# RWKV products phase: per-tile sums of the first two modulation vectors alternate between two PSUM banks and are copied to SBUF as they are made

A Trainium2 kernel in raw Bass, reviewed for correctness before it was run.

## The reference

~~~python
import jax, jax.numpy as jnp
from jax import lax
import numpy as np
D_MODEL = 1024
BATCH = 1
SEQ = 512
DEPTH = 2
N_MIXERS = 2
RWKV_HEAD_SIZE = 64
RWKV_HEADS = D_MODEL // RWKV_HEAD_SIZE
DECAY_LORA = 64
AAA_LORA = 64
GATE_LORA = 160
GN_EPS = 64e-5
N_SHIFT_BRANCHES = 6
POOL_WINDOWS = (2, 4, 8, 16)
POOL_GROUPS = 4
POOL_GROUP_WIDTH = D_MODEL // POOL_GROUPS
PEER_HEADS = 8
N_KEYS = 128
N_EXPERTS = N_KEYS * N_KEYS
PEER_TOPK = 16
PEER_DK = 256
PEER_DK_HALF = PEER_DK // 2
PEER_BLOCK = 128
ALPHA = (2 * DEPTH) ** 0.25
BETA = (8 * DEPTH) ** -0.25
LN_EPS = 1e-5
N_MOD = 6
kernel_name = 'hybrid_rwkv7_pool_peer_deepnorm_adaln'
def layer_norm(x, g, b):
    xf = x.astype(jnp.float32)
    mu = jnp.mean(xf, axis=-1, keepdims=True)
    var = jnp.mean(jnp.square(xf - mu), axis=-1, keepdims=True)
    return ((xf - mu) * lax.rsqrt(var + LN_EPS)).astype(x.dtype) * g + b
def wkv7_scan(r, decay, k, v, a_vec, b_vec):
    B, S, H, N = r.shape
    def step(state, inp):
        r_t, w_t, k_t, v_t, a_t, b_t = inp
        sa = jnp.einsum('bhvk,bhk->bhv', state, a_t)
        state = (state * w_t[:, :, None, :] + sa[..., None] * b_t[:, :, None, :]
                 + v_t[..., None] * k_t[:, :, None, :])
        y = jnp.einsum('bhvk,bhk->bhv', state, r_t)
        return state, y
    xs = tuple(jnp.moveaxis(t, 1, 0) for t in (r, decay, k, v, a_vec, b_vec))
    s0 = jnp.zeros((B, H, N, N), jnp.float32)
    _, ys = lax.scan(step, s0, xs)
    return jnp.moveaxis(ys, 0, 1)
def rwkv7_time_mix(h, mu, w_rkv, w0, w1, w2, a0, a1, a2, g1, g2, k_k, k_a, r_k, lnx_g, lnx_b, w_o):
    B, S, D = h.shape
    H, N = RWKV_HEADS, RWKV_HEAD_SIZE
    f32 = jnp.float32
    xx = jnp.pad(h, ((0, 0), (1, 0), (0, 0)))[:, :-1] - h
    xs = h[None] + xx[None] * mu[:, None, None, :]
    r, k, v = jnp.einsum('nbsd,nde->nbse', xs[:3], w_rkv)
    w = -jax.nn.softplus(-(w0 + jnp.tanh(xs[3] @ w1) @ w2).astype(f32)) - 0.5
    decay = jnp.exp(-jnp.exp(w))
    a = jax.nn.sigmoid(a0 + (xs[4] @ a1) @ a2)
    g = jax.nn.sigmoid(xs[5] @ g1) @ g2
    kk = (k * k_k).astype(f32).reshape(B, S, H, N)
    kk = kk * lax.rsqrt(jnp.maximum(jnp.sum(kk * kk, axis=-1, keepdims=True), 1e-24))
    k = k * (1 + (a - 1) * k_a)
    rh, kh, vh, ah = (t.astype(f32).reshape(B, S, H, N) for t in (r, k, v, a))
    y = wkv7_scan(rh, decay.reshape(B, S, H, N), kh, vh, -kk, kk * ah)
    ym = jnp.mean(y, axis=-1, keepdims=True)
    yv = jnp.mean(jnp.square(y - ym), axis=-1, keepdims=True)
    y = ((y - ym) * lax.rsqrt(yv + GN_EPS)).reshape(B, S, D) * lnx_g + lnx_b
    bonus = jnp.sum(rh * kh * r_k, axis=-1, keepdims=True) * vh
    y = (y + bonus.reshape(B, S, D)).astype(h.dtype)
    return (y * g) @ w_o
def multiscale_pool_mix(h, w_in, w_grp, scale, w_out):
    B, S, D = h.shape
    z = (h @ w_in).astype(jnp.float32).reshape(B, S, POOL_GROUPS, POOL_GROUP_WIDTH)
    cs = jnp.cumsum(z, axis=1)
    t = jnp.arange(S)
    pooled = []
    for gi, win in enumerate(POOL_WINDOWS):
        cg = cs[:, :, gi]
        lag = jnp.pad(cg, ((0, 0), (win, 0), (0, 0)))[:, :S]
        cnt = jnp.minimum(t + 1, win).astype(jnp.float32)[None, :, None]
        pooled.append((cg - lag) / cnt)
    p = (jnp.stack(pooled, axis=2) - z).astype(h.dtype)
    y = jnp.einsum('bsgc,gce->bsge', p, w_grp).reshape(B, S, D) * scale
    return y @ w_out
def peer_ffn(h, w_q, keys, u_tab, v_tab):
    B, S, D = h.shape
    K = PEER_TOPK
    q = (h @ w_q).reshape(B, S, PEER_HEADS, 2, PEER_DK_HALF)
    s = jnp.einsum('bshpd,hpkd->bshpk', q, keys).astype(jnp.float32)
    s_top, i_top = lax.top_k(s, K)
    cand = (s_top[..., 0, :, None] + s_top[..., 1, None, :]).reshape(B, S, PEER_HEADS, K * K)
    cand_idx = (i_top[..., 0, :, None] * N_KEYS + i_top[..., 1, None, :]).reshape(B, S, PEER_HEADS, K * K)
    best, pos = lax.top_k(cand, K)
    idx = jnp.take_along_axis(cand_idx, pos, axis=-1)
    gate = jax.nn.softmax(best, axis=-1).astype(h.dtype)
    nb = B * (S // PEER_BLOCK)
    hb = h.reshape(nb, PEER_BLOCK, D)
    ib = idx.reshape(nb, PEER_BLOCK, PEER_HEADS, K)
    gb = gate.reshape(nb, PEER_BLOCK, PEER_HEADS, K)
    def block(args):
        hx, ix, gx = args
        u_sel = jnp.take(u_tab, ix, axis=0)
        act = jax.nn.gelu(jnp.einsum('thkd,td->thk', u_sel, hx), approximate=False)
        v_sel = jnp.take(v_tab, ix, axis=0)
        return jnp.einsum('thk,thkd->td', gx * act, v_sel)
    return lax.map(block, (hb, ib, gb)).reshape(B, S, D)
def _normal(key, shape, scale):
    return jax.random.normal(key, shape, jnp.float32) * scale
def setup_inputs(seed: int = 0) -> dict:
    key = jax.random.key(seed)
    ks = list(jax.random.split(key, 32))
    D = D_MODEL
    n_rwkv = (DEPTH + 1) // 2
    n_pool = DEPTH // 2
    H, N = RWKV_HEADS, RWKV_HEAD_SIZE
    return {
        'x': _normal(ks[0], (BATCH, SEQ, D), 1.0),
        'c': _normal(ks[1], (BATCH, D), 1.0),
        'ada_w': _normal(ks[2], (DEPTH, D, N_MOD * D), D ** -0.5),
        'ada_b': _normal(ks[3], (DEPTH, N_MOD * D), 0.02),
        'ln_g': 1.0 + _normal(ks[4], (DEPTH, 2, D), 0.05),
        'ln_b': _normal(ks[5], (DEPTH, 2, D), 0.02),
        'rw_mu': jax.random.uniform(ks[6], (n_rwkv, N_SHIFT_BRANCHES, D), jnp.float32),
        'rw_w_rkv': _normal(ks[7], (n_rwkv, 3, D, D), D ** -0.5),
        'rw_w0': jax.random.uniform(ks[8], (n_rwkv, D), jnp.float32, -6.0, -1.0),
        'rw_w1': _normal(ks[9], (n_rwkv, D, DECAY_LORA), 0.5 * D ** -0.5),
        'rw_w2': _normal(ks[10], (n_rwkv, DECAY_LORA, D), 0.5 * DECAY_LORA ** -0.5),
        'rw_a0': _normal(ks[11], (n_rwkv, D), 0.1),
        'rw_a1': _normal(ks[12], (n_rwkv, D, AAA_LORA), D ** -0.5),
        'rw_a2': _normal(ks[13], (n_rwkv, AAA_LORA, D), AAA_LORA ** -0.5),
        'rw_g1': _normal(ks[14], (n_rwkv, D, GATE_LORA), D ** -0.5),
        'rw_g2': _normal(ks[15], (n_rwkv, GATE_LORA, D), GATE_LORA ** -0.5),
        'rw_k_k': 0.85 + _normal(ks[16], (n_rwkv, D), 0.05),
        'rw_k_a': 1.0 + _normal(ks[17], (n_rwkv, D), 0.05),
        'rw_r_k': _normal(ks[18], (n_rwkv, H, N), 0.1),
        'rw_lnx_g': 1.0 + _normal(ks[19], (n_rwkv, D), 0.05),
        'rw_lnx_b': _normal(ks[20], (n_rwkv, D), 0.02),
        'rw_w_o': _normal(ks[21], (n_rwkv, D, D), BETA * D ** -0.5),
        'pl_w_in': _normal(ks[22], (n_pool, D, D), D ** -0.5),
        'pl_w_grp': _normal(ks[23], (n_pool, POOL_GROUPS, POOL_GROUP_WIDTH, POOL_GROUP_WIDTH), POOL_GROUP_WIDTH ** -0.5),
        'pl_scale': 1.0 + _normal(ks[24], (n_pool, D), 0.1),
        'pl_w_out': _normal(ks[25], (n_pool, D, D), BETA * D ** -0.5),
        'pe_w_q': _normal(ks[26], (DEPTH, D, PEER_HEADS * PEER_DK), D ** -0.5),
        'pe_keys': _normal(ks[27], (DEPTH, PEER_HEADS, 2, N_KEYS, PEER_DK_HALF), PEER_DK_HALF ** -0.5),
        'pe_u': _normal(ks[28], (DEPTH, N_EXPERTS, D), D ** -0.5),
        'pe_v': _normal(ks[29], (DEPTH, N_EXPERTS, D), BETA),
    }
def reference(x, c, ada_w, ada_b, ln_g, ln_b, rw_mu, rw_w_rkv, rw_w0, rw_w1, rw_w2, rw_a0, rw_a1, rw_a2,
              rw_g1, rw_g2, rw_k_k, rw_k_a, rw_r_k, rw_lnx_g, rw_lnx_b, rw_w_o,
              pl_w_in, pl_w_grp, pl_scale, pl_w_out, pe_w_q, pe_keys, pe_u, pe_v):
    B = x.shape[0]
    cond = jax.nn.silu(c)
    for i in range(DEPTH):
        mod = (cond @ ada_w[i] + ada_b[i]).reshape(B, N_MOD, D_MODEL)[:, :, None, :]
        shift1, scale1, gate1, shift2, scale2, gate2 = (mod[:, n] for n in range(N_MOD))
        j = i // N_MIXERS
        h = x * (1 + scale1) + shift1
        if i % N_MIXERS == 0:
            y = rwkv7_time_mix(h, rw_mu[j], rw_w_rkv[j], rw_w0[j], rw_w1[j], rw_w2[j], rw_a0[j], rw_a1[j],
                               rw_a2[j], rw_g1[j], rw_g2[j], rw_k_k[j], rw_k_a[j], rw_r_k[j],
                               rw_lnx_g[j], rw_lnx_b[j], rw_w_o[j])
        else:
            y = multiscale_pool_mix(h, pl_w_in[j], pl_w_grp[j], pl_scale[j], pl_w_out[j])
        x = layer_norm(ALPHA * x + gate1 * y, ln_g[i, 0], ln_b[i, 0])
        h = x * (1 + scale2) + shift2
        y = peer_ffn(h, pe_w_q[i], pe_keys[i], pe_u[i], pe_v[i])
        x = layer_norm(ALPHA * x + gate2 * y, ln_g[i, 1], ln_b[i, 1])
    return x
_drawn_inputs = setup_inputs
def setup_inputs(seed=0):
    import zlib
    import numpy as np
    out = dict(_drawn_inputs(seed))
    spreads = {}
    factors = {'rw_w1': 2.95, 'rw_w2': 3.056, 'rw_a0': 3.197, 'rw_lnx_g': 3.126, 'rw_lnx_b': 4.54}
    for name, (base, spread) in spreads.items():
        noise = np.random.default_rng([zlib.crc32(name.encode()), seed]).standard_normal(out[name].shape)
        drawn = base * np.exp(spread * noise) if base else spread * noise
        out[name] = __import__('jax').numpy.asarray(drawn.astype(out[name].dtype))
    for name, factor in factors.items():
        out[name] = (out[name] * factor).astype(out[name].dtype)
    return out
~~~

## The kernel before

This version failed with a data race:

~~~text
PsumBankConflict: PSUM bank conflict (core 0): PE WRITE(rwp_ps) and the earlier DVE READ(rwp_ps) both use PSUM bank 6, partitions 0-31, and nothing orders them: the earlier instruction is DVE instruction #23 and engine PE is only synchronized with DVE instructions through #22. Two engines may not access one 2048-byte PSUM bank within the same 32-partition quadrant at the same time, reads included and whether or not their bytes overlap (here partitions 0-127 on DVE and 0-127 on PE): the bank is one single-ported RAM per partition and the hardware does not arbitrate. On trn2 the NEFF runs to completion and NRT reports TRAINIUM_NC_ERROR_TYPE_PSUM_COLLISION (NRT_EXEC_COMPLETED_WITH_ERR, code 1004), a colliding read can return corrupted data and a colliding Activation or DVE write is mostly dropped; measured for every pairing of a PE write, an Activation read or write and a DVE read or write in one block, clean across quadrants and across banks. Order the two with a semaphore wait, or put them on different banks. (neuron-cc's scheduler fences such pairs, in a pass concourse does not run; Tile serializes the accesses to each PSUM bank.)
Prior Instruction I-354 : DVE TensorTensor wait:S[rwp_first_summed]>=1 out=[dt.float32@const_modT_52_set:[[96, 128], [8, 2]]] in=[dt.float32@rwp_ps_set+3152:[[4096, 128], [8, 2]], dt.float32@rwp_bias1_73_set:[[16, 128], [8, 2]]] op=AluOpType.add  update:S[rwp_shifts]++1
[cut]
~~~

Parts that the change does not touch are left out, as marked.

~~~python
from contextlib import ExitStack
import concourse.bass as bass
from concourse import mybir
F32 = mybir.dt.float32
F32R = mybir.dt.float32r
U32 = mybir.dt.uint32
ALU = mybir.AluOpType
ACT = mybir.ActivationFunctionType
AX = mybir.AxisListType
P = 128
HEAD = 64
TOPK = 16
POOL_WINDOWS = (2, 4, 8, 16)
DEPTH = 2
ALPHA = (2 * DEPTH) ** 0.25
LN_EPS = 1e-5
GN_EPS = 64e-5
N_MOD = 6
LOG_DECAY = -float(2.718281828459045 ** -0.5)
LOWEST = -3.0e38
class Chain:
    def __init__(self, eng, sem, per=0):
        self.eng, self.sem, self.per, self.base, self.n, self.turn = eng, sem, per, 0, 0, None
    def __call__(self, ins):
        self.send(ins)
        self.wait()
    def send(self, ins):
        ins.then_inc(self.sem, 1)
        self.n += 1
# ... lines 30 to 35 left out
        self.base, self.n, self.turn = self.base + self.n - first * self.per, 0, turn
    def leave(self, turns):
        assert self.n == self.per, f"{self.n} signals in a turn, {self.per} said"
        self.base, self.n, self.turn = self.base + turns * self.per, 0, None
def hold(eng, spare):
    eng.sem_inc(spare, 1)
def signals(nc, ctx, prefix):
    made = []
    def sem(name):
        made.append(nc.alloc_semaphore(prefix + name))
        return made[-1]
    def end():
        nc.clear_and_free_semaphores(made)
        nc.all_engine_barrier()
    ctx.callback(end)
    return sem
class Arena:
    def __init__(self, nc, prefix, offset, end):
        self.nc, self.prefix, self.offset, self.end = nc, prefix, offset, end
    def __call__(self, name, shape, dtype=F32):
        size = 4
        for n in shape[1:]:
            size *= n
        t = self.nc.alloc_sbuf_tensor_at(f"{self.prefix}_{name}", shape, dtype, offset=self.offset)
        self.offset += (size + 31) // 32 * 32
        assert self.offset <= self.end, f"{self.prefix}_{name} ends at {self.offset} of {self.end}"
        return t
def rows(ap):
    return ap.rearrange("(t p) d -> p t d", p=P)
FIRST_MODS = 2
BESIDE_PRODUCTS = DEPTH * N_MOD - FIRST_MODS
AT_COND, AT_BIAS = 88, 96
COLS = AT_BIAS + DEPTH * N_MOD * 8
SCAN_LEVELS = 5
HALF_P = P // 2
def scan_views(held):
    at, views = 0, {}
    for name, n in (("masks", 4 * P), ("sums", 2 * P), ("eye", HALF_P), ("pairs", HALF_P), ("levels", SCAN_LEVELS * HALF_P),
                    ("spread", 8 * P)):
        views[name] = held[:, at:at + n]
        at += n
    return views
def turn_x(pe, const, x_sb, banks, x_loaded, x_turned, h_made):
    TT, KT = x_sb.shape[1], x_sb.shape[2] // P
    for k in range(KT):
        if k >= 2:
            pe.wait_ge(h_made, k - 1)
        for t in range(TT):
            if k == 0 and x_loaded is not None:
                pe.wait_ge(x_loaded[t], 16)
            mm = pe.transpose(banks[k % 2][:, t * P:(t + 1) * P], x_sb[:, t, k * P:(k + 1) * P], const["ident"][:])
        mm.then_inc(x_turned, 1)
def modulate(nc, dve, const, layer, which, banks, hT, at, x_turned, h_made):
    KT, S = hT.shape[1], 512
    for k in range(KT):
        dve.wait_ge(x_turned, k + 1)
        col = (layer * N_MOD + which) * KT + k
        shift, scale = const["modT"][:, col:col + 1], const["modT"][:, col + KT:col + KT + 1]
        nc.vector.tensor_scalar(hT[:, k, at:at + S], banks[k % 2][:, 0:S], scale, shift, ALU.mult,
                                ALU.add).then_inc(h_made, 1)
def phase_rwkv_products(nc, const, arena, rw, xT, p, cols_in, const_in, heads_in, scan_in, ada, mod_rows):
    with ExitStack() as ctx:
        sem = signals(nc, ctx, "rwp_")
        KT, S = xT.shape[1], xT.shape[2]
        D = KT * P
        TT = S // P
        HALF = D // 2
        DL, AL, GL = p["w1"].shape[1], p["a1"].shape[1], p["g1"].shape[1]
        GR = GL - P
        NH = D // HEAD
        modT, ones = const["modT"], const["ones"]
        cols = const["cols"]
        cond, biasT, raw = const["cond"], cols[:, AT_BIAS:COLS], const["mod_raw"]
        hT = arena("hT", [P, KT, S + 1])
        xs = arena("xs", [P, 2, KT, S])
        OWN, MORE = KT, TT
        w_own = arena("w", [P, OWN, D])
        w = [w_own[:, n] for n in range(OWN)] + [rw["s"][:, n] for n in range(MORE)]
        tw, ta, tg = arena("tw", [DL + 1, S]), arena("ta", [AL, S]), arena("tg", [P, 2, S])
        sq, sig, mu1 = arena("sq", [P, 2, S]), arena("sig", [P, KT]), arena("mu1", [P, 48])
        mod_acc, to_sum, bias1 = arena("mod_acc", [P, D]), arena("to_sum", [P, KT, NH]), arena("bias1", [P, 2 * KT])
        held = rw["held"]
        w1 = held[:, 0:KT * DL].rearrange("p (k e) -> p k e", e=DL)
        a1 = held[:, KT * DL:KT * (DL + AL)].rearrange("p (k e) -> p k e", e=AL)
        g1 = held[:, KT * (DL + AL):KT * (DL + AL + GL)].rearrange("p (k e) -> p k e", e=GL)
        NF = 4
        first_w = [rw[n][:].rearrange("p k s -> p (k s)")[:, 2 * D * b:2 * D * b + 2 * D].rearrange("p (m k q) -> p m k q", m=2, q=P)
                   for n in ("kT", "aT") for b in range(2)]
        first_acc = [sq[:, b, 0:2 * P].rearrange("p (m q) -> p m q", q=P) for b in range(2)]
        mod_w = rw["g"]
        NM = mod_w.shape[1]
        mod_sum = [mod_acc[:], rw["aT"][:].rearrange("p k s -> p (k s)")[:, 0:D]]
        raw_rows = sq[0:modT.shape[1], 0, 0:P]
        w2, a2, g2a, g2b = w[0][0:DL + 1, :], w[1][0:AL, :], w[2], w[3][0:GR, :]
        RING = 6
        ps = ctx.enter_context(nc.psum_tensor("rwp_ps", [P, 8, 512], F32))
        ring, mod_bank, norm_bank = [ps[:, b] for b in range(RING)], ps[:, 6], ps[:, 7]
        AT_FIRST = BESIDE_PRODUCTS * KT
        first_sums = mod_bank[:, AT_FIRST:AT_FIRST + 2 * KT].rearrange("p (m k) -> p m k", k=KT)
        cols_loaded, const_loaded, held_loaded = sem("cols_loaded"), sem("const_loaded"), sem("held_loaded")
        x_loaded = [sem(f"x{k}_loaded") for k in range(KT)]
        sig_made, cond_made, mu1_made = sem("sig"), sem("cond"), sem("mu1")
        first_loaded = [sem(f"first{n}_loaded") for n in range(NF)]
        first_step, first_summed, shifts_made = sem("first_step"), sem("first_summed"), sem("shifts")
        mod_loaded = [sem(f"mod{n}_loaded") for n in range(NM)]
        mod_used, mod_summed, raw_made = sem("mod_used"), sem("mod_summed"), sem("raw_made")
        raw_turned, rows_made, rows_stored = sem("raw_turned"), sem("rows_made"), sem("rows_stored")
        h_made, pad_made, row_made = sem("h_made"), sem("pad_made"), sem("row_made")
        w_loaded, lora_loaded, low_loaded = [sem(f"w{n}_loaded") for n in range(OWN + MORE)], sem("lora_loaded"), sem("low_loaded")
        part_made, xs_made, product_done, evacuated = sem("part_made"), sem("xs_made"), sem("product_done"), sem("evacuated")
        sq_made, norm_step, norm_max, norm_root = sem("sq"), sem("norm_step"), sem("norm_max"), sem("norm_root")
        R0, K0, V0 = 0, KT, 2 * KT
        TW = V0 + RING
        V6 = TW + 1
        S0 = V6 + KT - RING
        TG = S0 + 2 * TT
        TA = TG + 2
        GA = TA + 1
        A0 = GA + TT
        GB = A0 + KT
        END = GB + TT
        xs_order = (0, 1, 2, 3, 5, 4)
        slot_of = {0: 0, 1: 1, 2: 0, 3: 1, 5: 1, 4: 0}
        free_after = {2: K0, 3: V0, 5: TW + 1, 4: S0}
        mods_after = {1: 2, 2: 4, 3: 2, 4: 2}
        assert sum(mods_after.values()) == BESIDE_PRODUCTS
        def w_at(n, k):
            at = KT * n + k
            return at % (OWN + MORE), 16 * (at // (OWN + MORE) + 1)
        block = ctx.enter_context(nc.Block())
        @block.sync
        def _(sp):
            def load_first(k):
                if k >= NF:
                    sp.wait_ge(first_step, KT * (k - NF + 1))
                for m in range(2):
                    sp.dma_start(first_w[k % NF][:, m].rearrange("p k q -> p (k q)"), ada[m, k]).then_inc(first_loaded[k % NF], 16)
            def load_w(n, k):
                slot, _ = w_at(n, k)
                sp.dma_start(w[slot], p["w_rkv"][n][k * P:(k + 1) * P, :]).then_inc(w_loaded[slot], 16)
            sp.dma_start(cols[:], cols_in).then_inc(cols_loaded, 16)
            load_first(0)
            sp.dma_start(const["made"][:], const_in).then_inc(const_loaded, 16)
            for k in range(KT):
                if k + 1 < KT:
                    load_first(k + 1)
                sp.dma_start(hT[:, k, 1:S + 1], xT[:, k]).then_inc(x_loaded[k], 16)
                load_w(0, k)
            for k in range(MORE):
                load_w(1, k)
            sp.dma_start(to_sum[:].rearrange("p m h -> p (m h)"), heads_in).then_inc(const_loaded, 16)
            for t, name in ((w1, "w1"), (a1, "a1"), (g1, "g1")):
                sp.dma_start(t, p[name].rearrange("(k p) e -> p k e", p=P)).then_inc(lora_loaded, 16)
            sp.wait_ge(product_done, K0)
            for k in range(MORE, KT):
                load_w(1, k)
            for k in range(KT - MORE):
                load_w(2, k)
            sp.wait_ge(product_done, V0)
            for k in range(KT - MORE, KT):
                load_w(2, k)
            sp.dma_start(w2[0:DL], p["w2"]).then_inc(low_loaded, 16)
            sp.dma_start(w2[DL:DL + 1], p["w0"].rearrange("(a d) -> a d", a=1)).then_inc(low_loaded, 16)
            for dst, s in ((a2, p["a2"]), (g2a, p["g2"][0:P, :]), (g2b, p["g2"][P:GL, :])):
                sp.dma_start(dst, s).then_inc(low_loaded, 16)
            sp.wait_ge(product_done, TA + 1)
            sp.dma_start(held[:, 0:scan_in.shape[1]], scan_in).then_inc(held_loaded, 16)
            sp.wait_ge(rows_made, 1)
            sp.dma_start(mod_rows.rearrange("(m p) -> m p", p=P), raw_rows).then_inc(rows_stored, 16)
            sp.wait_ge(held_loaded, 16)
            sp.wait_ge(rows_stored, 16)
            sp.wait_ge(const_loaded, 32)
        @block.gpsimd
        def _(pool):
            pool.wait_ge(first_step, KT * 6)
            for n in range(BESIDE_PRODUCTS * KT):
                if n >= NM:
                    pool.wait_ge(mod_used, n - NM + 1)
                pool.dma_start(mod_w[:, n % NM], ada[FIRST_MODS + n // KT, n % KT]).then_inc(mod_loaded[n % NM], 16)
        @block.vector
        def _(dve):
            v = nc.vector
            ch = Chain(dve, sem("dve"))
            v.memset(tw[DL:DL + 1, :], 1.0).then_inc(row_made, 1)
            v.memset(hT[:, :, 0:1], 0.0).then_inc(pad_made, 1)
            dve.wait_ge(sig_made, 1)
            v.tensor_tensor(cond[:], cols[:, AT_COND:AT_BIAS], sig[:], ALU.mult).then_inc(cond_made, 1)
            v.tensor_scalar(mu1[:], cols[:, 0:48], -1.0, 1.0, ALU.mult, ALU.add).then_inc(mu1_made, 1)
            ch.send(v.tensor_copy(bias1[:, 0:KT], biasT[:, 0:KT]))
            ch(v.tensor_scalar(bias1[:, KT:2 * KT], biasT[:, KT:2 * KT], 1.0, None, ALU.add))
            dve.wait_ge(cond_made, 1)
            dve.wait_ge(pad_made, 1)
            dve.wait_ge(mu1_made, 1)
            bias_of = bias1[:].rearrange("p (m k) -> p m k", k=KT)
            shift_of = modT[:, 0:2 * KT].rearrange("p (m k) -> p m k", k=KT)
            def sum_first(k):
                acc = first_acc[k % 2]
                dve.wait_ge(first_loaded[k % NF], 32 * (k // NF + 1))
                if k >= 2:
                    dve.wait_ge(first_summed, k - 1)
                for i in range(KT):
                    part = first_w[k % NF][:, :, i]
                    if i == 0:
                        v.tensor_scalar(acc, part, cond[:, 0:1], None, ALU.mult).then_inc(first_step, 1)
                    else:
                        dve.wait_ge(first_step, KT * k + i)
                        v.scalar_tensor_tensor(out=acc, in0=part, scalar=cond[:, i:i + 1], in1=acc, op0=ALU.mult,
                                               op1=ALU.add).then_inc(first_step, 1)
            def make_h(k):
                dve.wait_ge(first_summed, k + 1)
                v.tensor_tensor(shift_of[:, :, k:k + 1], first_sums[:, :, k:k + 1], bias_of[:, :, k:k + 1], ALU.add).then_inc(shifts_made, 1)
                dve.wait_ge(shifts_made, k + 1)
                dve.wait_ge(x_loaded[k], 16)
                v.tensor_scalar(hT[:, k, 1:S + 1], hT[:, k, 1:S + 1], modT[:, KT + k:KT + k + 1], modT[:, k:k + 1], ALU.mult,
                                ALU.add).then_inc(h_made, 1)
            def shift_part(i, n, k):
                dve.wait_ge(h_made, k + 1)
                v.tensor_scalar(xs[:, slot_of[n], k], hT[:, k, 0:S], cols[:, n * KT + k:n * KT + k + 1], None,
                                ALU.mult).then_inc(part_made, 1)
            def own_part(i, n, k):
                dve.wait_ge(part_made, i * KT + k + 1)
                v.scalar_tensor_tensor(out=xs[:, slot_of[n], k], in0=hT[:, k, 1:S + 1], scalar=mu1[:, n * KT + k:n * KT + k + 1],
                                       in1=xs[:, slot_of[n], k], op0=ALU.mult, op1=ALU.add).then_inc(xs_made, 1)
            def add_mod(n):
                k, acc = n % KT, mod_sum[n // KT % 2]
                dve.wait_ge(mod_loaded[n % NM], 16 * (n // NM + 1))
                if k == 0:
                    if n >= 2 * KT:
                        dve.wait_ge(mod_summed, n // KT - 1)
                    v.tensor_scalar(acc, mod_w[:, n % NM], cond[:, 0:1], None, ALU.mult).then_inc(mod_used, 1)
                else:
                    dve.wait_ge(mod_used, n)
                    v.scalar_tensor_tensor(out=acc, in0=mod_w[:, n % NM], scalar=cond[:, k:k + 1], in1=acc, op0=ALU.mult,
                                           op1=ALU.add).then_inc(mod_used, 1)
            sum_first(0)
            for k in range(KT):
                if k + 1 < KT:
                    sum_first(k + 1)
                make_h(k)
                shift_part(0, 0, k)
                own_part(0, 0, k)
            dve.wait_ge(first_step, KT * KT)
            mods = 0
            for i, n in enumerate(xs_order):
                if n in free_after:
                    dve.wait_ge(product_done, free_after[n])
                if i > 0:
                    for k in range(KT + 1):
                        if k < KT:
                            shift_part(i, n, k)
                        if k >= 1:
                            own_part(i, n, k - 1)
                if n == 3:
                    n16 = rw["n16"]
                    dve.wait_ge(norm_step, KT)
                    v.tensor_scalar(n16[:], norm_bank[0:NH, :], 1e-24, None, ALU.max).then_inc(norm_max, 1)
                    dve.wait_ge(norm_root, 1)
                    ch(v.reciprocal(n16[:], n16[:]))
                for _ in range(mods_after.get(n, 0) * KT):
                    add_mod(mods)
                    mods += 1
            dve.wait_ge(mod_summed, BESIDE_PRODUCTS)
            two = FIRST_MODS * KT
            ch.send(v.tensor_copy(raw[:, two:], mod_bank[:, 0:BESIDE_PRODUCTS * KT]))
            ch(v.tensor_copy(raw[:, 0:two], mod_bank[:, AT_FIRST:AT_FIRST + two]))
            v.tensor_tensor(raw[:], raw[:], biasT, ALU.add).then_inc(raw_made, 1)
            dve.wait_ge(raw_made, 1)
            ch(v.tensor_copy(modT[:, two:], raw[:, two:]))
            for layer in range(DEPTH):
                for n in (1, 4):
                    m = layer * N_MOD + n
                    if m >= FIRST_MODS:
                        of_m = modT[:, m * KT:(m + 1) * KT]
                        ch(v.tensor_scalar(of_m, of_m, 1.0, None, ALU.add))
            dve.wait_ge(raw_turned, 1)
            v.tensor_copy(raw_rows, mod_bank[0:modT.shape[1], 0:P]).then_inc(rows_made, 1)
        @block.tensor
        def _(pe):
            count = [0]
            def sum_mod(n):
                pe.wait_ge(mod_used, KT * (n + 1))
                for k in range(KT):
                    mm = pe.matmul(mod_bank[:, n * KT + k:n * KT + k + 1], mod_sum[n % 2][:, k * P:(k + 1) * P], ones[:, 0:1],
                                   start=True, stop=True)
                mm.then_inc(mod_summed, 1)
            def sum_first(k):
                pe.wait_ge(first_step, KT * (k + 1))
                for m in range(2):
                    mm = pe.matmul(first_sums[:, m, k:k + 1], first_acc[k % 2][:, m], ones[:, 0:1], start=True, stop=True)
                mm.then_inc(first_summed, 1)
            def room(n):
                if n >= RING:
                    pe.wait_ge(evacuated, n - RING + 1)
                return ring[n % RING]
            def product(width, terms):
                n = count[0]
                out = room(n)[0:width, :]
                for j, (lhsT, rhs) in enumerate(terms):
                    mm = pe.matmul(out, lhsT, rhs, start=(j == 0), stop=(j == len(terms) - 1))
                mm.then_inc(product_done, 1)
                count[0] += 1
            def term(n, k, m):
                at, _ = w_at(n, k)
                x = xs[:, slot_of[n], k]
                if n < 2:
                    return w[at][:, m * P:(m + 1) * P], x
                half, t = divmod(m, TT)
                return x[:, t * P:(t + 1) * P], w[at][:, half * HALF:(half + 1) * HALF]
            def step(n, k):
                at, loaded = w_at(n, k)
                pe.wait_ge(w_loaded[at], loaded)
                pe.wait_ge(xs_made, KT * n + k + 1)
                for m in range(RING):
                    out = room(KT * n + m) if k == 0 else ring[(KT * n + m) % RING]
                    mm = pe.matmul(out, *term(n, k, m), start=(k == 0), stop=(k == KT - 1), skip_group_check=True)
                    if k == KT - 1:
                        mm.then_inc(product_done, 1)
                        count[0] += 1
            def rest(n, m):
                product(P, [term(n, k, m) for k in range(KT)])
            def sum_squares(m):
                pe.wait_ge(sq_made, m + 1)
                pe.matmul(norm_bank[0:NH, :], to_sum[:, m], sq[:, m % 2], start=(m == 0),
                          stop=(m == KT - 1)).then_inc(norm_step, 1)
            pe.wait_ge(const_loaded, 16)
            sum_first(0)
            for k in range(KT):
                if k + 1 < KT:
                    sum_first(k + 1)
                step(0, k)
            rest(0, 6)
            rest(0, 7)
            sums_in = {(1, 3): 0, (1, 6): 1, (2, 1): 3, (2, 4): 4, (2, 6): 5}
            for k in range(KT):
                if (1, k) in sums_in:
                    sum_mod(sums_in[1, k])
                step(1, k)
            pe.wait_ge(const_loaded, 32)
            sum_squares(0)
            sum_squares(1)
            rest(1, 6)
            sum_squares(2)
            sum_squares(3)
            sum_mod(2)
            rest(1, 7)
            sum_squares(4)
            sum_squares(5)
            for k in range(KT):
                if (2, k) in sums_in:
                    sum_mod(sums_in[2, k])
                step(2, k)
                if k == 0:
                    sum_squares(6)
                    sum_squares(7)
            pe.wait_ge(lora_loaded, 48)
            pe.wait_ge(xs_made, 4 * KT)
            product(DL, [(w1[:, k], xs[:, slot_of[3], k]) for k in range(KT)])
            rest(2, 6)
            sum_mod(6)
            rest(2, 7)
            assert count[0] == S0
            pe.wait_ge(low_loaded, 16 * 5)
            pe.wait_ge(row_made, 1)
            pe.wait_ge(evacuated, TW + 1)
            for half in range(2):
                for t in range(TT):
                    product(P, [(tw[:, t * P:(t + 1) * P], w2[:, half * HALF:(half + 1) * HALF])])
            sum_mod(7)
            pe.wait_ge(xs_made, 5 * KT)
            product(P, [(g1[:, k, 0:P], xs[:, slot_of[5], k]) for k in range(KT)])
            product(GR, [(g1[:, k, P:GL], xs[:, slot_of[5], k]) for k in range(KT)])
            pe.wait_ge(xs_made, 6 * KT)
            product(AL, [(a1[:, k], xs[:, slot_of[4], k]) for k in range(KT)])
            def gates(half):
                for t in range(TT):
                    cs = slice(half * HALF, (half + 1) * HALF)
                    product(P, [(tg[:, 0, t * P:(t + 1) * P], g2a[:, cs]), (tg[0:GR, 1, t * P:(t + 1) * P], g2b[:, cs])])
            pe.wait_ge(evacuated, TG + 2)
            gates(0)
            sum_mod(8)
            pe.wait_ge(evacuated, TA + 1)
            for m in range(KT):
                product(P, [(a2[:, m * P:(m + 1) * P], ta[:])])
            sum_mod(9)
            gates(1)
            assert count[0] == END
            pe.wait_ge(raw_made, 1)
            pe.transpose(mod_bank[0:modT.shape[1], 0:P], raw[:], const["ident"][:]).then_inc(raw_turned, 1)
        @block.scalar
        def _(act):
# ... lines 426 to 458 left out
            take(TA, ta[:], ACT.Copy, AL)
            act.wait_ge(mod_used, BESIDE_PRODUCTS * KT)
            take_gates(0)
            act.wait_ge(mod_summed, BESIDE_PRODUCTS)
            for m in range(KT):
                take(A0 + m, rw["aT"][:, m], ACT.Sigmoid, bias=cols[:, 56 + m:57 + m])
# ... lines 465 to 467 left out
def phase_rwkv_scan(nc, const, arena, rw, p, D, S, w_o, w_out):
    with ExitStack() as ctx:
        sem = signals(nc, ctx, "scan_")
        KT, TT = D // P, S // P
        NH = D // HEAD
        RH = NH // 2
        RT = RH * HEAD // P
        STREAMS, SH = 2, RH // 2
        RD = RH * HEAD
        H = HALF_P
        ROUNDS = 2 * TT
        CENTRE = -LOG_DECAY * P / 2
        LV = SCAN_LEVELS
# ... lines 481 to 488 left out
        AR = arena("AR", [P, KT, 2, P])
        BT, KS = arena("BT", [P, KT, P]), arena("KS", [P, KT, P])
# ... lines 491 to 507 left out
        XY = [ctx.enter_context(nc.psum_tensor(f"scan_xy{s}", [P, 2, 512], F32)) for s in range(STREAMS)]
        tB = [xy[:, :, 0:SH * H].rearrange("p b (i q) -> p b i q", q=H) for xy in XY]
        gB = ctx.enter_context(nc.psum_tensor("scan_g", [P, 4, 512], F32))
        zb = [gB[:, s, 0:SH * H].rearrange("p (i q) -> p i q", q=H) for s in range(STREAMS)]
        cumB = gB[:, 2:4].rearrange("p b (m i q) -> p (b m) i q", m=2, i=2)
        G = [XY[0][:, 0], XY[0][:, 1], XY[1][:, 0], XY[1][:, 1], gB[:, 0], gB[:, 1], XY[1][:, 0], XY[1][:, 1]]
# ... lines 514 to 548 left out
        def _(sp):
# ... lines 550 to 554 left out
            for k in range(KT):
                sp.dma_start(w_o["raw"][:, k], w_out[k * P:(k + 1) * P, :]).then_inc(wo_loaded[k], 16)
        @block.gpsimd
        def _(pool):
# ... lines 559 to 594 left out
            for k in range(SPLIT_EARLY):
                pool.wait_ge(wo_rounded, k + 1)
                g.tensor_tensor(w_o["lo"][:, k], w_o["raw"][:, k], w_o["hi"][:, k].bitcast(F32), ALU.subtract).then_inc(wo_split, 1)
        @block.vector
        def _(dve):
# ... lines 600 to 617 left out
            def make_stage(K):
                r, c, mine = where(K)
                dve.wait_ge(exps_made, 2 * K + 2)
                v.scalar_tensor_tensor(out=AR[:, mine, 0], in0=t0[:], scalar=-1.0, in1=AR[:, mine, 0], op0=ALU.mult, op1=ALU.mult)
                ch.send(v.tensor_tensor(BT[:, mine], t1[:], KS[:, mine], ALU.mult))
                v.tensor_tensor(AR[:, mine, 1], AR[:, mine, 1], chunk("rT", K), ALU.mult)
                dve.wait_ge(factor_made, 2 * K + 2)
# ... lines 625 to 658 left out
            def add_state(K):
# ... lines 660 to 662 left out
                for h in range(2):
                    part = half_of[h]
                    ch.send(v.tensor_tensor(state[part, mine, part], state[part, mine, part], ds[part], ALU.add))
                ch.wait()
                v.tensor_tensor(state[:, mine], state[:, mine], spread(fac[:, K // 2 % 2, mine], P), ALU.mult).then_inc(state_made, 1)
# ... lines 668 to 697 left out
            K = ROUNDS - 1
# ... lines 699 to 704 left out
        def _(act):
# ... lines 706 to 728 left out
            def round_wo(k):
                act.wait_ge(wo_loaded[k], 16)
                a.activation(w_o["hi"][:, k], w_o["raw"][:, k], ACT.Copy).then_inc(wo_rounded, 1)
            def root_of_variance(K):
                act.wait_ge(var_made, K + 1)
# ... lines 734 to 773 left out
            K = ROUNDS - 1
# ... lines 775 to 779 left out
        def _(pe):
# ... lines 781 to 983 left out
            K = ROUNDS - 1
            make_u(K)
            make_y(K)
def load_norm_rows(sp, kept, layer, which, mod_rows, ln_g, ln_b, loaded):
    D = ln_g.shape[0]
# ... lines 989 to 1011 left out
def norm_out(nc, dve, ch, nt, i, t, x, g_row, b_row):
# ... lines 1013 to 1015 left out
    dve.wait_ge(nt["dev_made"], i + 1)
    ch.send(v.reciprocal(dev, dev))
    ch(v.scalar_tensor_tensor(out=t, in0=t, scalar=mean, in1=g_row[:], op0=ALU.add, op1=ALU.mult))
    v.scalar_tensor_tensor(out=x, in0=t, scalar=dev, in1=b_row[:], op0=ALU.mult, op1=ALU.add).then_inc(nt["normed"], 1)
SPLIT_EARLY = 5
def phase_mixer_out(nc, const, arena, kept, y_rows, w, x, load_norm):
    with ExitStack() as ctx:
        sem = signals(nc, ctx, "out0_")
        xt, gate, g_row, b_row = kept["x"], kept["gate"], kept["g_row"], kept["b_row"]
        TT, D = xt.shape[1], xt.shape[2]
        KT, S = D // P, TT * P
        nt = norm_tiles(arena, sem, D, TT)
        yhi, ylo = arena("yhi", [P, KT, S], F32R), arena("ylo", [P, KT, S], F32R)
        ps = ctx.enter_context(nc.psum_tensor("out0_ps", [P, 6, 512], F32))
# ... lines 1030 to 1039 left out
        def _(pool):
            for k in range(SPLIT_EARLY, KT):
                nc.gpsimd.tensor_tensor(w["lo"][:, k], w["raw"][:, k], w["hi"][:, k].bitcast(F32), ALU.subtract).then_inc(wlo_made, 1)
        @block.tensor
        def _(pe):
# ... lines 1045 to 1095 left out
def phase_pool_mixer(nc, const, arena, base, kept, w_in, load_norm, p):
    with ExitStack() as ctx:
        sem = signals(nc, ctx, "pool_")
        xt, gate, g_row, b_row = kept["x"], kept["gate"], kept["g_row"], kept["b_row"]
        TT, D = xt.shape[1], xt.shape[2]
        KT, S = D // P, TT * P
        GROUPS = len(POOL_WINDOWS)
        TPG = KT // GROUPS
        PAD = 16
        FIRST = 4
# ... lines 1106 to 1118 left out
        ps = ctx.enter_context(nc.psum_tensor("pool_ps", [P, 8, 512], F32))
# ... lines 1120 to 1229 left out
        def _(dve):
            v = nc.vector
            ch = Chain(dve, sem("dve"))
            ch.send(v.memset(zT[:, :, 0:PAD], 0.0))
            ch.send(v.memset(s_a[:, :, 0:PAD], 0.0))
            ch(v.memset(s_b[:, :, 0:PAD], 0.0))
            def make_h(k):
                dve.wait_ge(x_turned, k + 1)
                col = N_MOD * KT + k
                shift, by = const["modT"][:, col:col + 1], const["modT"][:, col + KT:col + KT + 1]
                v.tensor_scalar(hT[:, k], xb[k % 2], by, shift, ALU.mult, ALU.add).then_inc(h_made, 1)
            def split_h(k):
# ... lines 1242 to 1253 left out
            for g, win in enumerate(POOL_WINDOWS):
                ch.send(v.tensor_scalar(first_inv[:, g], first_inv[:, g], float(win), None, ALU.min))
            ch.wait()
            ch(v.reciprocal(first_inv[:], first_inv[:]))
# ... lines 1258 to 1260 left out
            for g, win in enumerate(POOL_WINDOWS):
# ... lines 1262 to 1264 left out
                elif g == 2:
                    for k in range(4, KT - 1):
                        split_w(k)
                two = slice(g * TPG, (g + 1) * TPG)
                dve.wait_ge(z_made, (g + 1) * TPG)
                if g > 0:
                    dve.wait_ge(p_made, g)
                src, dst, other, reach = zT[:, two], s_a, s_b, 1
                while reach < win:
                    ch(v.tensor_tensor(dst[:, :, PAD:], src[:, :, PAD:], src[:, :, PAD - reach:PAD + S - reach], ALU.add))
                    src, dst, other, reach = dst[:], other, dst, 2 * reach
                weights = first_inv[:, g].unsqueeze(1).to_broadcast([P, TPG, PAD])
                ch(v.tensor_tensor(dst[:, :, PAD:2 * PAD], src[:, :, PAD:2 * PAD], weights, ALU.mult))
                ch(v.tensor_tensor(zT[:, two, PAD:2 * PAD], dst[:, :, PAD:2 * PAD], zT[:, two, PAD:2 * PAD], ALU.subtract))
                v.scalar_tensor_tensor(out=zT[:, two, 2 * PAD:], in0=src[:, :, 2 * PAD:], scalar=1.0 / win, in1=zT[:, two, 2 * PAD:],
                                       op0=ALU.mult, op1=ALU.subtract).then_inc(p_made, 1)
            split_w(KT - 1)
# ... lines 1282 to 1290 left out
HEAD_TILES = 7
BETWEEN_TILES = 8
BLOCK_TILES = 16
NU, NH, NL = 6, 3, 4
TURN = 12
NG = 8
FIRST_DOTS = 8
HEAD_DOTS = 10
BETWEEN_DOTS = 3
EARLY_ROWS = 16
EXP_AT, TURN_AT = 4, 2
WITH_NORM = 3
FETCH_LAG = 3
def phase_peer(nc, const, arena, kept, pe_t, name, layer, w_q, keysT, uT, u_rows, v_tab, v_rows, mod_rows, w_dram, gelu_dram,
               load_norm, dst, w_next=None):
    with ExitStack() as ctx:
        sem = signals(nc, ctx, name + "_")
        x_sb = kept["x"]
        TT, D = x_sb.shape[1], x_sb.shape[2]
        KT, S = D // P, TT * P
        DT, GT = TT - 1, TT - 1
        SD = DT * P
        HEADS = w_q.shape[0]
        SLOTS = HEADS * TOPK
        ET = uT.shape[0]
        G = 4
        GROUPS = P // G
        A_TILE = GROUPS // BLOCK_TILES
        AT_BETWEEN = HEADS * HEAD_TILES
        AT_BLOCKS = AT_BETWEEN + BETWEEN_TILES
        AT_LAST = AT_BLOCKS + DT * BLOCK_TILES
        LAST_TILES = ET - AT_LAST
        HALF, HALF_TILES, PIECES = GROUPS // 2, BLOCK_TILES // 2, 4
        assert LAST_TILES >= NU + HALF_TILES and GROUPS % BLOCK_TILES == 0
        AT_DOTS = FIRST_DOTS + (HEADS - 2) * HEAD_DOTS + BETWEEN_DOTS
        V_TURNS = (ET - NU - 2) // TURN
# ... lines 1327 to 1386 left out
        acc = ctx.enter_context(nc.psum_tensor(f"{name}_acc", [P, TT, D], F32))
# ... lines 1388 to 1416 left out
        with nc.Block() as block:
# ... lines 1418 to 1744 left out
            def _(dve):
# ... lines 1746 to 1768 left out
                def together(instructions):
                    for ins in instructions:
                        ch.send(ins)
                    fill()
                    ch.wait()
# ... lines 1774 to 1780 left out
                for n in range(HEADS):
# ... lines 1782 to 1797 left out
                    bflat = bpos[:].rearrange("p t k -> p (t k)")
                    ch.send(v.tensor_scalar(half_u[:, 0], bflat, 4, None, ALU.logical_shift_right))
                    ch(v.tensor_scalar(half_u[:, 1], bflat, TOPK - 1, None, ALU.bitwise_and))
                    ch(v.tensor_copy(half_f[:], half_u[:]))
# ... lines 1802 to 1877 left out
def hybrid_trunk(nc, x, xT, ada, ln_g, ln_b, cols_in, const_in, heads_in, scan_in, rw_w_rkv, rw_w0, rw_w1, rw_w2, rw_a1, rw_a2,
# ... lines 1879 to 1881 left out
    S, D = x.shape
    KT, TT = D // P, S // P
    dram = lambda name, shape: nc.dram_tensor(name, shape, F32, kind="Internal").ap()
# ... lines 1885 to 1889 left out
    made = fixed("made", [P, 3 * P])
    const = dict(made=made, ident=made[:, 0:P], ones=made[:, P:2 * P], iota=made[:, 2 * P:3 * P],
                 cols=fixed("cols", [P, COLS]), cond=fixed("cond", [P, KT]),
                 **{n: fixed(n, [P, DEPTH * N_MOD * KT]) for n in ("modT", "mod_raw")})
    kept_at = (end - 4 * (S // P + 3) * D) // 32 * 32
    area = lambda prefix, offset=fixed.offset, end=end: Arena(nc, prefix, offset, end)
# ... lines 1896 to 1902 left out
    phase_rwkv_products(nc, const, area("rwp", rwa.offset), rw, xT, pr, cols_in, const_in, heads_in, scan_in, ada, mod_rows)
    w_o = dict(raw=area("woraw", fixed.offset)("w", [P, KT, D]), lo=area("wolo", fixed.offset)("w", [P, KT, D], F32R),
               hi=area("wohi", fixed.offset + 4 * KT * D)("w", [P, KT, D], F32R))
    phase_rwkv_scan(nc, const, area("scan", rwa.offset), rw, pr, D, S, w_o, rw_w_o[0])
# ... lines 1907 to 1913 left out
    E = pe_v.shape[0] // DEPTH
# ... lines 1915 to 1922 left out
_INS = ["x", "xT", "ada", "ln_g", "ln_b", "cols", "const", "heads", "scan", "rw_w_rkv", "rw_w0", "rw_w1", "rw_w2", "rw_a1", "rw_a2",
        "rw_g1", "rw_g2", "rw_lnx_g", "rw_lnx_b", "rw_w_o", "pl_w_in", "pl_w_grp", "pl_scale", "pl_w_out",
        "pe_wqP", "pe_keysT", "pe_uT", "pe_u", "pe_v"]
def constants(np):
# ... lines 1927 to 1929 left out
    heads = np.concatenate([one(np.arange(16)[None, :] == 2 * m + p // HEAD) for m in range(8)], 1)
    made = np.concatenate([one(p == q), np.ones((P, P), np.float32), np.broadcast_to(q, (P, P)).astype(np.float32)], 1)
    masks = np.concatenate([one(q > p), one(q >= p), one(q > p), one(q >= p)], 1)
    sums = np.concatenate([one(q >= p), one(q > p)], 1)
# ... lines 1934 to 1940 left out
def laid_out(np, inputs):
# ... lines 1942 to 1952 left out
    L, D, _ = w_q.shape
    H = keys.shape[1]
# ... lines 1955 to 1959 left out
def kernel(**inputs):
# ... lines 1961 to 1966 left out
    for name in _INS:
        a = np.ascontiguousarray(inputs[name])
        arrays[f"in_{name}"] = a
        args.append(nc.dram_tensor(f"in_{name}", a.shape, mybir.dt.from_np(a.dtype), kind="ExternalInput").ap())
    args.append(nc.dram_tensor("out", arrays["in_x"].shape, F32, kind="ExternalOutput").ap())
# ... lines 1972 to 1975 left out
~~~

## The change

The first layer's shift and scale are summed tile by tile on the tensor engine while the vector engine consumes earlier tiles. To keep the two engines off one PSUM bank, tile k's two columns now go to bank 6 or bank 7 by the parity of k. The vector engine copies them at once into `mod_raw` and signals `raw_taken`, and the tensor engine waits for that signal before it reuses the bank. The bulk copy of the first sixteen columns at the end of the phase is then unnecessary.

~~~diff
--- before.py
+++ after.py
@@ -129,15 +129,15 @@
         w2, a2, g2a, g2b = w[0][0:DL + 1, :], w[1][0:AL, :], w[2], w[3][0:GR, :]
         RING = 6
         ps = ctx.enter_context(nc.psum_tensor("rwp_ps", [P, 8, 512], F32))
         ring, mod_bank, norm_bank = [ps[:, b] for b in range(RING)], ps[:, 6], ps[:, 7]
-        AT_FIRST = BESIDE_PRODUCTS * KT
-        first_sums = mod_bank[:, AT_FIRST:AT_FIRST + 2 * KT].rearrange("p (m k) -> p m k", k=KT)
+        first_sums = [b[:, 0:2 * KT].rearrange("p (m k) -> p m k", k=KT) for b in (mod_bank, norm_bank)]
         cols_loaded, const_loaded, held_loaded = sem("cols_loaded"), sem("const_loaded"), sem("held_loaded")
         x_loaded = [sem(f"x{k}_loaded") for k in range(KT)]
         sig_made, cond_made, mu1_made = sem("sig"), sem("cond"), sem("mu1")
         first_loaded = [sem(f"first{n}_loaded") for n in range(NF)]
-        first_step, first_summed, shifts_made = sem("first_step"), sem("first_summed"), sem("shifts")
+        first_step, first_summed = sem("first_step"), sem("first_summed")
+        raw_taken, shifts_made = sem("raw_taken"), sem("shifts")
         mod_loaded = [sem(f"mod{n}_loaded") for n in range(NM)]
         mod_used, mod_summed, raw_made = sem("mod_used"), sem("mod_summed"), sem("raw_made")
         raw_turned, rows_made, rows_stored = sem("raw_turned"), sem("rows_made"), sem("rows_stored")
         h_made, pad_made, row_made = sem("h_made"), sem("pad_made"), sem("row_made")
@@ -226,9 +226,9 @@
             dve.wait_ge(cond_made, 1)
             dve.wait_ge(pad_made, 1)
             dve.wait_ge(mu1_made, 1)
             bias_of = bias1[:].rearrange("p (m k) -> p m k", k=KT)
-            shift_of = modT[:, 0:2 * KT].rearrange("p (m k) -> p m k", k=KT)
+            shift_of, raw_of = (t[:, 0:2 * KT].rearrange("p (m k) -> p m k", k=KT) for t in (modT, raw))
             def sum_first(k):
                 acc = first_acc[k % 2]
                 dve.wait_ge(first_loaded[k % NF], 32 * (k // NF + 1))
                 if k >= 2:
@@ -242,9 +242,11 @@
                         v.scalar_tensor_tensor(out=acc, in0=part, scalar=cond[:, i:i + 1], in1=acc, op0=ALU.mult,
                                                op1=ALU.add).then_inc(first_step, 1)
             def make_h(k):
                 dve.wait_ge(first_summed, k + 1)
-                v.tensor_tensor(shift_of[:, :, k:k + 1], first_sums[:, :, k:k + 1], bias_of[:, :, k:k + 1], ALU.add).then_inc(shifts_made, 1)
+                v.tensor_copy(raw_of[:, :, k:k + 1], first_sums[k % 2][:, :, k:k + 1]).then_inc(raw_taken, 1)
+                dve.wait_ge(raw_taken, k + 1)
+                v.tensor_tensor(shift_of[:, :, k:k + 1], raw_of[:, :, k:k + 1], bias_of[:, :, k:k + 1], ALU.add).then_inc(shifts_made, 1)
                 dve.wait_ge(shifts_made, k + 1)
                 dve.wait_ge(x_loaded[k], 16)
                 v.tensor_scalar(hT[:, k, 1:S + 1], hT[:, k, 1:S + 1], modT[:, KT + k:KT + k + 1], modT[:, k:k + 1], ALU.mult,
                                 ALU.add).then_inc(h_made, 1)
@@ -295,10 +297,9 @@
                     add_mod(mods)
                     mods += 1
             dve.wait_ge(mod_summed, BESIDE_PRODUCTS)
             two = FIRST_MODS * KT
-            ch.send(v.tensor_copy(raw[:, two:], mod_bank[:, 0:BESIDE_PRODUCTS * KT]))
-            ch(v.tensor_copy(raw[:, 0:two], mod_bank[:, AT_FIRST:AT_FIRST + two]))
+            ch(v.tensor_copy(raw[:, two:], mod_bank[:, 0:BESIDE_PRODUCTS * KT]))
             v.tensor_tensor(raw[:], raw[:], biasT, ALU.add).then_inc(raw_made, 1)
             dve.wait_ge(raw_made, 1)
             ch(v.tensor_copy(modT[:, two:], raw[:, two:]))
             for layer in range(DEPTH):
@@ -319,10 +320,12 @@
                                    start=True, stop=True)
                 mm.then_inc(mod_summed, 1)
             def sum_first(k):
                 pe.wait_ge(first_step, KT * (k + 1))
+                if k >= 2:
+                    pe.wait_ge(raw_taken, k - 1)
                 for m in range(2):
-                    mm = pe.matmul(first_sums[:, m, k:k + 1], first_acc[k % 2][:, m], ones[:, 0:1], start=True, stop=True)
+                    mm = pe.matmul(first_sums[k % 2][:, m, k:k + 1], first_acc[k % 2][:, m], ones[:, 0:1], start=True, stop=True)
                 mm.then_inc(first_summed, 1)
             def room(n):
                 if n >= RING:
                     pe.wait_ge(evacuated, n - RING + 1)
~~~

## The check

The check is the build for the chip, then a run in the instruction-level simulator with its race detector on. The run must end, and the outputs must be finite and agree with the reference within bounds. The ways it can end:

A. it passes
B. a data race: two accesses to the same memory (SBUF, PSUM or DRAM) that nothing orders, a PSUM bank conflict among them
C. a semaphore race: a wait that different increments can meet, or an increment or clear that is not ordered with a wait and can change what the wait sees
D. deadlock or hang: instructions wait on each other for ever, whether the build finds the cycle, the simulator stops, or the run times out
E. NaN or inf turns up in an output or on the way
F. wrong values: finite, but they differ from the reference by more than the check allows
G. a read of memory that was never written or still holds another tile's data, or an access out of bounds
H. the build refuses the kernel: no space, an operand or instruction that the hardware rules do not allow, or a check of the builder such as low-precision accumulation
I. the chip stops the program with an error

## The review, before the run

**The reported conflict.**
- PE `sum_first(1)` now writes bank 7 while DVE's `make_h(0)` reads bank 6.
- PE returns to a bank at k+2, after `pe.wait_ge(raw_taken, k - 1)`. For k=2 the value 1 means that tile 0's copy has finished.
- DVE reads tile k only after `dve.wait_ge(first_summed, k + 1)`.
- Both directions are closed for k=0..7. `raw_taken` reaches 8, and PE's largest wait on it is 6.

**Other users of banks 6 and 7.**
- `sum_squares(0)` writes bank 7 after `step(0, 7)` has waited for `xs_made` 8. That signal follows `make_h(7)` in DVE's order.
- `sum_mod(0)` writes bank 6 after `mod_used` 8, which is later still.
- Columns 0..15 of bank 6 are overwritten by `sum_mod(0)` and `sum_mod(1)`, but `raw` already holds the first sums.
- Each first sum is a single `start=True, stop=True` matmul. By the Trainium skill's PSUM page a start clears written-bits and not data, so earlier columns survive.

**Data.** `raw_of[:, :, k:k+1]` is [P,2,1] on both sides of the copy. The wait on `raw_taken` k+1 covers the same-engine read that follows. The final `raw + biasT` sees all 96 columns written, and `modT[:, 0:16]` still uses `bias1`. No read of unwritten memory was found.

**Start-up order.** PE `sum_first(2)` needs `make_h(0)`, which needs `first_summed` 1, so there is no cycle. `const_loaded` 16 is safe: the `to_sum` DMA follows `load_first(6)`, which needs `first_step` 24 and hence PE's `sum_first(0)`.

**Buffers.** The `first_w`, `first_acc` and `w` slots are reused only after `first_step`, `first_summed` and `product_done`. `held` is reloaded after product TA.

**The rest of the phase.** The earlier run stopped at DVE instruction 23, so everything later is untested in that run and needs its own count.

With KT=8, TT=4 and RING=6:
- K0=8, V0=16, TW=22, V6=23, S0=25.
- TG=33, TA=35, GA=36, A0=40, GB=48.

These agree with the asserts on `count[0]`.

The tail of PE's program is `gates(0)`, `sum_mod(8)`, eight products `a2[:, m * P:(m + 1) * P]` with indices 40..47, `sum_mod(9)`, `gates(1)`. Each product calls `room(n)`, which waits for `evacuated` n-5:
- m=5 (n=45) needs 40, which `take_gates(0)` provides.
- m=6 (n=46) needs 41, which is the evacuation of product A0 itself.

ACT's order at that point is `take_gates(0)`, then `act.wait_ge(mod_summed, BESIDE_PRODUCTS)`, then `take(A0 + m, rw["aT"][:, m], ...)`. `BESIDE_PRODUCTS` is 12-2=10.

`mod_summed` rises once per `sum_mod`. Before the A products PE has run sums 0, 1, 2, 3, 4, 5, 6, 7 and 8, which makes 9. The tenth is `sum_mod(9)`, and PE reaches it only after product 47.

So ACT waits for `mod_summed` 10 with `evacuated` at 40, and PE waits at n=46 for `evacuated` 41. DVE can finish `add_mod(79)`, since that needs only `mod_summed` 8. It then stops at `dve.wait_ge(mod_summed, BESIDE_PRODUCTS)`. Nothing visible on DVE, Pool or SP increments `evacuated` or `mod_summed`.

ACT's wait has a reason. `mod_sum[1]` occupies the first D columns of `aT`, and `sum_mod(9)` reads them, so the wait cannot simply be dropped. Six ring banks cannot hold eight unevacuated A products, and the cycle is closed.

One reservation is that the body of `take` is hidden. The waits on `evacuated` TW+1, TG+2 and TA+1 all fit one increment per product, in product order.

**Least trusted place.** PE's `sum_mod(9)`, placed after the A products, against ACT's wait for ten sums.

A 5%, B 4%, C 1%, D 86%, E 1%, F 2%, G 0.5%, H 0.5%, I 0%.

Forecast: D.

## The result

The version deadlocked.

~~~text
DeadlockException: Deadlock detected!
simulate(): machine quiescent with 53 timeline(s) still parked — deadlock:
  core 0 I-1331: parked on DeviceAcquire { device: Engine { engine: PE, component: WAIT_STAGE }, role: OTHER, parts: DeviceParts { mask: 65535, mode: 0 } }
  core 0 I-1331: parked on SemWait { wait: SyncWait { sync_type: semaphore, id: 126, ant_name: Some("rwp_mod_used"), wait_mode: sem_ge_imm, wait_value: Some(56), wait_reg: None }, receive_overhead_ns: 29 }
  core 0 I-1332: parked on DeviceAcquire { device: Engine { engine: PE, component: WAIT_STAGE }, role: OTHER, parts: DeviceParts { mask: 65535, mode: 0 } }
  core 0 I-1333: parked on DeviceAcquire { device: Engine { engine: PE, component: WAIT_STAGE }, role: OTHER, parts: DeviceParts { mask: 65535, mode: 0 } }
  core 0 I-1334: parked on DeviceAcquire { device: Engine { engine: PE, component: WAIT_STAGE }, role: OTHER, parts: DeviceParts { mask: 65535, mode: 0 } }
  core 0 I-1335: parked on DeviceAcquire { device: Engine { engine: PE, component: WAIT_STAGE }, role: OTHER, parts: DeviceParts { mask: 65535, mode: 0 } }
  core 0 I-1336: parked on DeviceAcquire { device: Engine { engine: PE, component: WAIT_STAGE }, role: OTHER, parts: DeviceParts { mask: 65535, mode: 0 } }
  core 0 I-1337: parked on DeviceAcquire { device: Engine { engine: PE, component: WAIT_STAGE }, role: OTHER, parts: DeviceParts { mask: 65535, mode: 0 } }
  core 0 I-1338: parked on DeviceAcquire { device: Engine { engine: PE, component: WAIT_STAGE }, role: OTHER, parts: DeviceParts { mask: 65535, mode: 0 } }
  core 0 I-1340: parked on DeviceAcquire { device: Engine { engine: PE, component: ISSUE_QUEUE }, role: OTHER, parts: DeviceParts { mask: 65535, mode: 0 } }
  core 0 I-143: parked on SemWait { wait: SyncWait { sync_type: semaphore, id: 151, ant_name: Some("rwp_product_done"), wait_mode: sem_ge_imm, wait_value: Some(36), wait_reg: None }, receive_overhead_ns: 0 }
  core 0 I-1542: parked on SemWait { wait: SyncWait { sync_type: semaphore, id: 151, ant_name: Some("rwp_product_done"), wait_mode: sem_ge_imm, wait_value: Some(25), wait_reg: None }, receive_overhead_ns: 8 }
  core 0 I-1544: parked on DeviceAcquire { device: Engine { engine: Activation, component: WAIT_STAGE }, role: OTHER, parts: DeviceParts { mask: 65535, mode: 0 } }
  core 0 I-1546: parked on DeviceAcquire { device: Engine { engine: Activation, component: WAIT_STAGE }, role: OTHER, parts: DeviceParts { mask: 65535, mode: 0 } }
[cut]
~~~

## The repair

A later version passed the same check. Against the failing version:

~~~diff
--- before.py
+++ after.py
@@ -285,23 +285,23 @@
                     for k in range(KT + 1):
                         if k < KT:
                             shift_part(i, n, k)
                         if k >= 1:
                             own_part(i, n, k - 1)
                 if n == 3:
                     n16 = rw["n16"]
                     dve.wait_ge(norm_step, KT)
                     v.tensor_scalar(n16[:], norm_bank[0:NH, :], 1e-24, None, ALU.max).then_inc(norm_max, 1)
-                    dve.wait_ge(norm_root, 1)
-                    ch(v.reciprocal(n16[:], n16[:]))
                 for _ in range(mods_after.get(n, 0) * KT):
                     add_mod(mods)
                     mods += 1
+            dve.wait_ge(norm_root, 1)
+            ch(v.reciprocal(n16[:], n16[:]))
             dve.wait_ge(mod_summed, BESIDE_PRODUCTS)
             two = FIRST_MODS * KT
             ch(v.tensor_copy(raw[:, two:], mod_bank[:, 0:BESIDE_PRODUCTS * KT]))
             v.tensor_tensor(raw[:], raw[:], biasT, ALU.add).then_inc(raw_made, 1)
             dve.wait_ge(raw_made, 1)
             ch(v.tensor_copy(modT[:, two:], raw[:, two:]))
             for layer in range(DEPTH):
                 for n in (1, 4):
                     m = layer * N_MOD + n
@@ -408,24 +408,24 @@
             product(P, [(g1[:, k, 0:P], xs[:, slot_of[5], k]) for k in range(KT)])
             product(GR, [(g1[:, k, P:GL], xs[:, slot_of[5], k]) for k in range(KT)])
             pe.wait_ge(xs_made, 6 * KT)
             product(AL, [(a1[:, k], xs[:, slot_of[4], k]) for k in range(KT)])
             def gates(half):
                 for t in range(TT):
                     cs = slice(half * HALF, (half + 1) * HALF)
                     product(P, [(tg[:, 0, t * P:(t + 1) * P], g2a[:, cs]), (tg[0:GR, 1, t * P:(t + 1) * P], g2b[:, cs])])
             pe.wait_ge(evacuated, TG + 2)
+            sum_mod(8)
             gates(0)
-            sum_mod(8)
+            sum_mod(9)
             pe.wait_ge(evacuated, TA + 1)
             for m in range(KT):
                 product(P, [(a2[:, m * P:(m + 1) * P], ta[:])])
-            sum_mod(9)
             gates(1)
             assert count[0] == END
             pe.wait_ge(raw_made, 1)
             pe.transpose(mod_bank[0:modT.shape[1], 0:P], raw[:], const["ident"][:]).then_inc(raw_turned, 1)
         @block.scalar
         def _(act):
             def take(n, out, func, width=P, bias=0.0):
                 act.wait_ge(product_done, n + 1)
                 nc.scalar.activation(out, ring[n % RING][0:width, :], func, bias=bias).then_inc(evacuated, 1)
~~~

## Which parts matter

Each of these was run through the same check:

- the repair without its part at lines 299 to 299 (from `dve.wait_ge(mod_summed, BESIDE_PRODUCTS)`) of the failing version: produced NaN or inf ("NonfiniteError: scan_xy0 has 262 nonfinite elements, 0.3997802734375%")
- the repair without its part at lines 422 to 422 (from `sum_mod(9)`) of the failing version: failed with a data race ("PsumBankConflict: PSUM bank conflict (core 0): PE WRITE(rwp_ps) and the earlier DVE READ(rwp_ps) both use PSUM bank 6, partitions 0-31, and nothing orders them: the earlier instruction is DVE instruction #273 and engine PE is only synchronized with DVE instructions through #271. Two engines may not access one 2048-byte PSUM bank within the same 32-partition quadrant at the same time, reads included and whether or not their bytes overlap (here partitions 0-127 on DVE and 0-127 on PE): the bank is one single-ported RAM per partition and the hardware does n")
- only the part of the repair at lines 294 to 295 (from `dve.wait_ge(norm_root, 1)`) of the failing version: deadlocked, as before
- only the part of the repair at lines 299 to 299 (from `dve.wait_ge(mod_summed, BESIDE_PRODUCTS)`) of the failing version: deadlocked, as before
- only the part of the repair at lines 417 to 418 (from `gates(0)`) of the failing version: deadlocked, as before
- only the part of the repair at lines 422 to 422 (from `sum_mod(9)`) of the failing version: deadlocked, as before

## Why

The run stops in a cycle of three engines, on lines that this change did not touch. The earlier version stopped at the race on DVE instruction #23, long before them.

**PE.** With KT=8, product 22 is `product(DL, ...)` and product 23 is `rest(2, 6)`. Then comes `sum_mod(6)`, and after it `rest(2, 7)`, which is product 24. `sum_mod(6)` begins with `pe.wait_ge(mod_used, KT * (n + 1))`, which is 56. That is the parked wait on `rwp_mod_used` with value 56.

**DVE.** `mods_after` is `{1: 2, 2: 4, 3: 2, 4: 2}`, so trips n=1 and n=2 make `add_mod` 0 to 47 and trip n=3 makes 48 to 63. In trip n=3, `dve.wait_ge(norm_root, 1)` stands before the `add_mod` loop. `mod_used` can therefore not pass 48 until `norm_root` arrives.

**ACT.** A wait for `rwp_product_done` 25 is parked, with later Activation instructions behind it. `take` waits for `n + 1`, so this reads as the evacuation of product 24. DVE's own wait for 25 (`free_after[4]`, S0) lies in trip n=4, which is out of reach while `mod_used` is below 56.

The text shown omits both DVE's parked line and ACT's signal of `norm_root`. Elimination places DVE. PE has passed `sum_mod(5)` (`mod_used` 48) and `pe.wait_ge(xs_made, 4 * KT)`, so DVE has finished the shifts of n=3. All eight `sum_squares` were issued, so `norm_step` 8 arrives. `add_mod(48)` needs `mod_summed` 5, and six sums are done; its `mod_loaded` wait depends only on Pool DMAs gated by earlier `mod_used` counts. Only `norm_root` remains, and no printed engine raises it, so ACT must signal it after taking product 24.

The cycle: DVE at `norm_root` waits for ACT. ACT at product 24 waits for PE. PE at `sum_mod(6)`, just before product 24, waits for DVE's `add_mod(55)`.

A second cycle lies behind it. ACT waits for ten `mod_summed` before `take(A0 + m, ...)`. PE's program places `sum_mod(9)`, the tenth, after eight A products in a ring of six, and product 46 needs `evacuated` 41, which is product A0. Deleting only lines 294-295 removes the `norm_root` wait and still deadlocks, which fits this cycle. That run's waits are not shown.

**The repair.**
- Deleting the wait and reciprocal inside trip n=3 opens the first cycle: DVE makes its sums without waiting for `norm_root`.
- Adding both again after the loop does not open a cycle; it keeps the reciprocal. Without it the run gave nonfinite values in `scan_xy0`.
- `sum_mod(9)` before the A products opens the second cycle, since the tenth sum no longer waits behind the full ring.
- Deleting the old `sum_mod(9)` stops it running twice. With both, PE wrote bank 6 again, unordered with a DVE read of it.
- The runs of the `gates(0)` part alone and of the line 422 part alone still deadlock; both keep the `norm_root` wait in place.

This cures the order and silences nothing. Moving `sum_mod(8)` ahead of `gates(0)` looks unnecessary by count: products 36 to 39 need at most `evacuated` 34, and 35 has been waited for. That was not run by itself. The bank alternation and `raw_taken` have no part in the deadlock.

## On a chip

The fault would hang a chip too: the engines run separate instruction streams that meet only through semaphores, and these three waits can never be met. The Trainium skill's page Debugging Trainium Hangs names an unsatisfiable set of semaphore waits as a cause of kernel-level hangs, and the execute would be expected to end in a timeout; no run on a chip is shown.

## The review in hindsight

The letter was right, but the place named was not where the run stopped. The review put the stop at product 46 against ACT's wait for ten sums; the machine stopped earlier, at `sum_mod(6)` before product 24.

The step that slipped is "DVE can finish `add_mod(79)`, since that needs only `mod_summed` 8". It counted `mod_summed` and passed over `dve.wait_ge(norm_root, 1)`, which stands before `add_mod(48)` in trip n=3. Two thirds of the cycle were visible: that wait gates `mod_used` 56, and PE needs 56 before it may issue product 24. ACT's signal of `norm_root` is in lines left out, so the cycle could not be proved. Still, `norm_root` should have been listed as an open wait, because no printed line raises it.

The cycle that the review did count out is supported: deleting the `norm_root` wait alone still deadlocked, and the passing version moves `sum_mod(9)` ahead of the A products.

Its claim that the changed bank and `raw_taken` code was sound agrees with the run, which went past it.

## What to carry to other kernels

When a fix lets a run go past an early stop, check the code behind that stop as new, since the stopped run had not reached it. For each wait in an engine's program, list the signals that this engine gives later, and ask whether the engine that must satisfy the wait needs one of them first, directly or through other engines. A side job placed between main products, such as a sum or a reciprocal, couples the engines' orders. Count a ring's free slots against any consumer that waits for something its producer issues only after more products than the ring holds, and expect a second cycle behind the first.
